# A change to a kernel

A Trainium2 kernel in raw Bass. Each change is traced through the code before it is run; then its result is given, and at the end why.

## The inputs

From the reference program:

~~~python
D_MODEL = 1024
BATCH = 1
SEQ = 512
DEPTH = 1
DEC_BATCH = 8
DEC_SEQ = 8
PAST_LEN = 1024
PAGE_SIZE = 128
POOL_WIDTH = D_MODEL // 2
POOL_WINDOWS = (2, 4, 8, 16)
POOL_GROUPS = len(POOL_WINDOWS)
POOL_GROUP_WIDTH = POOL_WIDTH // POOL_GROUPS
POOL_STATE = max(POOL_WINDOWS) - 1
HEAD_DIM = 64
N_HEADS = (D_MODEL - POOL_WIDTH) // HEAD_DIM
N_KV = 2
REP = N_HEADS // N_KV
NSA_WIDTH = N_HEADS * HEAD_DIM
KV_WIDTH = N_KV * HEAD_DIM
L_CMP = 32
STRIDE = 16
L_SEL = 64
TOP_N = 16
WINDOW = 512
N_BUCKETS = 32
MAX_DIST = 128
D_FF = ((8 * D_MODEL // 3 + 127) // 128) * 128
IN_WIDTH = POOL_WIDTH + NSA_WIDTH + 6 * KV_WIDTH + 3 * N_HEADS
ALPHA = (2.0 * DEPTH) ** 0.25
BETA = (8.0 * DEPTH) ** -0.25
Q_BLOCK = 64
LN_EPS = 1e-5
NEG = -1e30
kernel_name = "hymba_pool_nsa_macaron_decode_step"
~~~

The reference program's inputs, by name, type and shape:

~~~text
x_prompt: float32 [1, 512, 1024]
x_sample: float32 [8, 8, 1024]
c_prompt: float32 [1, 1024]
c_sample: float32 [8, 1024]
cache_k_cmp: float32 [1, 80, 128, 2, 64]
cache_v_cmp: float32 [1, 80, 128, 2, 64]
cache_k_slc: float32 [1, 80, 128, 2, 64]
cache_v_slc: float32 [1, 80, 128, 2, 64]
page_table: int32 [8, 8]
state_k_win: float32 [1, 8, 512, 2, 64]
state_v_win: float32 [1, 8, 512, 2, 64]
state_pool: float32 [1, 8, 15, 512]
w_ada: float32 [1, 1024, 9216]
b_ada: float32 [1, 9216]
ln_gain: float32 [1, 3, 1024]
ln_bias: float32 [1, 3, 1024]
w_ffn1_in: float32 [1, 1024, 5632]
w_ffn1_out: float32 [1, 2816, 1024]
w_ffn2_in: float32 [1, 1024, 5632]
w_ffn2_out: float32 [1, 2816, 1024]
w_in: float32 [1, 1024, 1816]
w_phi_k1: float32 [1, 2048, 64]
w_phi_k2: float32 [1, 64, 64]
w_phi_v1: float32 [1, 2048, 64]
w_phi_v2: float32 [1, 64, 64]
cmp_pos: float32 [1, 32, 64]
w_pool: float32 [1, 4, 128, 128]
pool_scale: float32 [1, 512]
w_out: float32 [1, 1024, 1024]
rel_bias: float32 [8, 32]
~~~

## The kernel

This version passes the check below. Parts that the changes do not touch are left out, as marked.

~~~python
from contextlib import ExitStack
import numpy as np
import concourse.bass as bass
from concourse import mybir
F32 = mybir.dt.float32
F32R = mybir.dt.float32r
I32 = mybir.dt.int32
ALU = mybir.AluOpType
ACT = mybir.ActivationFunctionType
AX = mybir.AxisListType
P = 128
D = 1024
KT = D // P
TP = 512
NB = 8
NI = 8
TS = NB * NI
# ... lines 18 to 23 stand in the diff
PAST, PAGE = 1024, 128
NPG = PAST // PAGE
WIN = 512
LC, STR = 32, 16
CP = (TP - LC) // STR + 1
# ... lines 29 to 33 left out
ALPHA = 2.0 ** 0.25
# ... lines 35 to 38 left out
QSC = -(DH ** -0.5)
EOFF = 128
BTW = EOFF + PAST + NI
# ... lines 42 to 50 stand in the diff
    CH0[_n], SL0[_n] = _c, tuple(_s)
    _c, _s = _c + _k, [_s[0] + _a, _s[1] + _b]
NCHUNK = _c
PV_BADA, PV_G, PV_B, PV_PS = 0, 72, 96, 120
PV_N = 124
SHIFT = (0, 24, 48)
SCALE = (8, 32, 56)
GATE = (16, 40, 64)
ACOL = 256
ADA_PRE, ADA_IN, ADA_OUT = 8, FT, 36 - 8 - FT
# ... lines 61 to 66 left out
def build(nc, x_prompt, x_sample, c_prompt, c_sample, cache_k_cmp, cache_v_cmp, cache_k_slc, cache_v_slc,
# ... lines 68 to 73 left out
    with ExitStack() as ctx:
        def sb(name, shape, dt=F32, where=ctx):
            return where.enter_context(nc.sbuf_tensor(name, shape, dt))
        def sem(name):
            return ctx.enter_context(nc.semaphore(name))
        XT = sb("XT", [P, KT, T])
        RAW = sb("RAW", [P, 2, WCH])
        WH = sb("WH", [P, 2, WCH], F32R)
        WL = sb("WL", [P, 2, WCH], F32R)
        AW = sb("AW", [P, 2, WCH])
        ADA = sb("ADA", [P, 72, NC])
        PV = sb("PV", [P, PV_N])
        CT = sb("CT", [P, KT, 32])
        SEL = sb("SEL", [P, NC])
        IDN = sb("IDN", [P, P])
        ONE = sb("ONE", [P, P])
        EPSC = sb("EPSC", [P, 1])
        IX = sb("IX", [1, NB * NPG], I32)
        T2 = sb("T2", [P, 2, T])
        RSUM = sb("RSUM", [P, P])
        COV = sb("COV", [P, NBLK])
        JV = sb("JV", [P, NBLK - 3])
# ... lines 96 to 101 stand in the diff
        HH = sb("HH", [P, FT, T], F32R, over)
        HL = sb("HL", [P, FT, T], F32R, over)
        over.close()
        AR2N, AR1N = 2 * KT * T, 2 * FT * T
        AR2 = sb("AR2", [P, AR2N])
        AR1 = sb("AR1", [P, AR1N])
# ... lines 108 to 120 left out
        ps = ctx.enter_context(nc.psum_tensor("ps", [P, 8, 512], F32))
# ... lines 122 to 126 left out
        chunk_mm = sem("chunk_mm")
        slot_free = [sem("slot_free0"), sem("slot_free1")]
# ... lines 129 to 143 left out
        ct_ready = sem("ct_ready")
        pv_t = sem("pv_t")
        x_t = sem("x_t")
# ... lines 147 to 159 stand in the diff
        us_ready = sem("us_ready")
# ... lines 161 to 170 stand in the diff
            return ap.rearrange("p (h t) -> p h t", h=2)
        def tile_at(tensor, m):
            return tensor[:, ds(m, 1), :].rearrange("p a (h t) -> p (a h) t", h=2)
        def load_chunk(sp, n, slot, parts):
            sp.wait_ge(split_done, n + 1)
            for dst, src in parts:
                sp.dma_start(dst, src).then_inc(raw_full[slot], 16)
# ... lines 178 to 191 left out
        def lo(dve, n, slot):
            dve.wait_ge(hi_done, n + 1)
            nc.vector.tensor_tensor(WL[:, slot, :], RAW[:, slot, :], WH[:, slot, :].bitcast(F32),
                                    ALU.subtract).then_inc(split_done, 1)
        def first_pair(pe, ph, made):
            pe.wait_ge(split_done, CH0[ph] + 1 + 3)
            for s in range(2):
                pe.wait_ge(slot_free[s], SL0[ph][s] + 1)
            for k in range(KT):
                pe.wait_ge(u_split, made + k + 1)
                for s in range(2):
                    w = (CH0[ph] + s) % 2
                    for q, (W, R) in enumerate(((WH, UH), (WH, UL), (WL, UH))):
                        for h in range(2):
                            mm = nc.tensor.matmul(ps[:, 2 * s + h, 0:HT], W[:, w, k * P:(k + 1) * P],
                                                  R[:, k, h * HT:(h + 1) * HT], start=(k == 0 and q == 0),
# ... lines 208 to 216 stand in the diff
                    for h in range(2):
                        mm = nc.tensor.matmul(ps[:, 2 * uslot + h, 0:HT], W[:, wslot, k * P:(k + 1) * P],
                                              R[:, k0 + k, h * HT:(h + 1) * HT],
                                              start=(first and k == 0 and q == 0),
                                              stop=(last and k == nk - 1 and q == 2))
            mm.then_inc(chunk_mm, 1)
        def next_chunk(ph, j):
            names = [q[0] for q in PHASES if q[1]]
            sizes = {q[0]: q[1] for q in PHASES}
            if j + 1 < sizes[ph]:
                return ph, j + 1
            i = names.index(ph) + 1
            return (names[i], 0) if i < len(names) else None
        def split_args(ph, j, it=None, per=0):
            n = CH0[ph] + j
            slot = n % 2
            k = (j - (slot - CH0[ph]) % 2) // 2
            full = landed(ph, slot, k)
            if it is not None:
                n = n + it * per
                full = full + it * (16 * DMAS[ph] * (per // 2))
            return n, slot, full
        AFTER = ("ffn1_in", "w_in", "ffn2_in")
        UCNT = (0, 1, 3)
        def mod_dve(m, i):
            buf = T2[:, m % 2, :]
# ... lines 243 to 252 left out
            nc.vector.tensor_tensor(us, us, sh, ALU.add).then_inc(u32_ready, 1)
        def mod_lo(dve, m, i):
            dve.wait_ge(uh_done, KT * UCNT[i] + m + 1)
            nc.vector.tensor_tensor(UL[:, m, :], T2[:, m % 2, :], UH[:, m, :].bitcast(F32),
                                    ALU.subtract).then_inc(u_split, 1)
# ... lines 258 to 329 stand in the diff
                xs = XT[:, m, TP:T].rearrange("p (b t) -> p b t", b=NB)
                us = T2[:, m % 2, TP:T].rearrange("p (b t) -> p b t", b=NB)
                sc = ADA[:, SCALE[mod] + m, 1:NC].unsqueeze(2).to_broadcast([P, NB, NI])
                sh = ADA[:, SHIFT[mod] + m, 1:NC].unsqueeze(2).to_broadcast([P, NB, NI])
# ... lines 334 to 342 stand in the diff
            buf = T2[:, 0, :]
            nc.vector.tensor_tensor(buf[:, 0:HT].unsqueeze(1), ps[:, 2 * s:2 * s + 1, 0:HT],
                                    g[:, :, 0:1].to_broadcast([P, 1, HT]), ALU.mult)
            nc.vector.tensor_tensor(buf[:, HT:TP].unsqueeze(1), ps[:, 2 * s + 1:2 * s + 2, 0:TP - HT],
                                    g[:, :, 0:1].to_broadcast([P, 1, TP - HT]), ALU.mult)
            nc.vector.tensor_tensor(buf[:, TP:T].rearrange("p (b t) -> p b t", b=NB),
                                    ps[:, 2 * s + 1, TP - HT:HT].rearrange("p (b t) -> p b t", b=NB),
                                    g[:, 0, 1:NC].unsqueeze(2).to_broadcast([P, NB, NI]),
                                    ALU.mult).then_inc(slot_free[s], 1)
            nc.vector.drain()
            nc.vector.scalar_tensor_tensor(out=XT[:, ds(m, 1), :], in0=XT[:, ds(m, 1), :], scalar=ALPHA,
                                           in1=buf.unsqueeze(1), op0=ALU.mult, op1=ALU.add)
            nc.vector.drain()
            nc.vector.tensor_tensor(RS[:, :].unsqueeze(1), RS[:, :].unsqueeze(1), XT[:, ds(m, 1), :], ALU.add)
        def ffn_pe(pe, i):
# ... lines 358 to 376 left out
            pe.wait_ge(hl_done, FT * i + 1)
            def out_body(it, ada):
                for s in range(2):
                    pe.wait_ge(slot_free[s], SL0[b][s] + 1 + it)
                    k0 = 0
                    n = it * 2 + (s + ADA_PRE + ADA_IN)
                    for c, nk in enumerate(OUTK):
                        j = 3 * s + c
                        product(pe, CH0[b] + it * 6 + j, (CH0[b] + j) % 2, s, k0, nk, HH, HL, c == 0, c == 2)
                        k0 += nk
                        if ada and c < 2:
# ... lines 388 to 398 stand in the diff
                in_act(act, i, a, 0, j, split_args(a, j + 1) if j else None)
            with act.Fori(1, FT // 2 - 1) as it:
                for j in range(4):
                    in_act(act, i, a, it, j, split_args(a, j + 1, it, 4))
# ... lines 403 to 407 left out
            with act.Fori(0, KT // 2 - 1) as it:
                for j in range(6):
                    hi(act, *split_args(b, j + 1, it, 6))
                    if i == 1 and j % 3 == 1:
                        ada_copy(act, it * 2 + (j // 3 + ADA_PRE + ADA_IN), j // 3, 1)
            for j in range(6):
# ... lines 414 to 419 stand in the diff
            if i == 1 and j == 2:
                ada_copy(act, it * 2 + ADA_PRE, 0, 1)
            f = it * 2 + j // 2
            if j % 2 == 0:
                act.wait_ge(chunk_mm, CH0[a] + it * 4 + (j + 3))
                nc.scalar.activation(tok2(MU[:, :]), psv(0), ACT.Silu).then_inc(slot_free[0], 1)
            else:
                act.wait_ge(slot_free[1], SL0[a][1] + 2 + it * 2 + j // 2)
                nc.scalar.activation(HH[:, ds(f, 1), :], T2[:, 0, :].unsqueeze(1), ACT.Copy).then_inc(hh_done, 1)
# ... lines 429 to 442 left out
        def ffn_dve(dve, i):
# ... lines 444 to 457 left out
            if i == 2:
                dve.wait_ge(ln_out, 2 * KT)
            def out_body(it, nxts):
                for s in range(2):
                    for c in range(3):
                        nx = nxts(3 * s + c)
                        if nx:
                            lo(dve, nx[0], nx[1])
                    residual(dve, it * 2 + s, s, 0 if i == 1 else 2, CH0[b] + it * 6 + (3 * s + 2 + 3))
# ... lines 467 to 478 stand in the diff
            w2v = w2[0].rearrange("(k p) n -> p k n", p=P)
            with sp.Fori(0, FT // 2) as it:
                for j in range(4):
                    slot = (CH0[a] + j) % 2
                    col = (it * 2 + j // 2) * P + (j % 2) * FF
# ... lines 484 to 487 left out
            def out_body(it, ada):
                for j in range(6):
                    slot = (CH0[b] + j) % 2
                    c = j % 3
                    k0, nk = sum(OUTK[:c]), OUTK[c]
                    load_chunk(sp, CH0[b] + it * 6 + j, slot,
                               [(RAW[:, slot, 0:nk * P].rearrange("p (k n) -> p k n", k=nk),
                                 w2v[:, k0:k0 + nk, ds((it * 2 + j // 3) * P, P)])])
                    if ada and j % 3 < 2:
                        ada_load(sp, it * 2 + (j // 3 + ADA_PRE + ADA_IN), j % 3)
# ... lines 498 to 507 left out
        def ada_part(pe, n, odd, half, pre=None):
            if half == 0:
                pe.wait_ge(ada_s, n + 1)
            if pre is None:
                pe.wait_ge(ada_full[half], (n - ADA_PRE) * 16 + 16)
                src = AW[:, half, :]
            else:
                pe.wait_ge(apre_full[n], 16)
                src = pre[:, half * 4 * ACOL:(half + 1) * 4 * ACOL]
# ... lines 517 to 553 left out
        def ada_evac_out(dve):
            dve.wait_ge(ada_sum, 2 + ADA_PRE + 1 + ADA_IN + ADA_OUT)
            ada_evac(2 * (ADA_PRE + ADA_IN), 5, 0, 2 * ADA_OUT)
            nc.vector.tensor_scalar(ADA[:, SCALE[2]:SCALE[2] + 8, :], ADA[:, SCALE[2]:SCALE[2] + 8, :], 1.0, None, ALU.add)
            nc.vector.tensor_scalar(ADA[:, GATE[2]:GATE[2] + 8, :], ADA[:, GATE[2]:GATE[2] + 8, :], 0.5, None, ALU.mult)
            nc.vector.drain()
            ada_fold(2)
# ... lines 561 to 565 left out
        QT = v1["QT"].rearrange("p (m t) -> p m t", m=15)
        NAT = v1["NAT"].rearrange("p (t n) -> p t n", t=5)
        NATP = v1["PX"][:, 0:1024].rearrange("p (t n) -> p t n", t=2)
        MKC, MVC, MKS, MVS, MKW, MVW, MG = 8, 9, 10, 11, 12, 13, 14
# ... lines 570 to 573 left out
        def win_parts(slot, c0, c1):
            wv = w_in[0].rearrange("(k p) n -> p k n", p=P)
            dst = RAW[:, slot, :].rearrange("p (k n) -> p k n", k=KT)
            return [(dst[:, :, 0:64], wv[:, :, c0]), (dst[:, :, 64:128], wv[:, :, c1])]
        NATG = []
# ... lines 579 to 583 left out
        def attn_sp(sp):
# ... lines 585 to 611 left out
            dst = RAW[:, slot, :].rearrange("p (k n) -> p k n", k=KT)
# ... lines 613 to 616 left out
            def out_load(q, j):
                slot = (n0 + j) % 2
                cols = ds((q + j) * P, P)
                dst = RAW[:, slot, :].rearrange("p (k n) -> p k n", k=KT)
# ... lines 621 to 666 left out
        def attn_pool(pool):
# ... lines 668 to 704 left out
            A_, B_ = PX[:, 0:528], PX[:, 528:1056]
            C_ = PX[:, 1056:1240].rearrange("p (b t) -> p b t", b=NB)
            D_ = PX[:, 1240:1424].rearrange("p (b t) -> p b t", b=NB)
# ... lines 708 to 713 left out
            for g, w in enumerate(POOLW):
# ... lines 715 to 718 left out
                cur, nxt, cs_, ns_ = A_, B_, C_, D_
# ... lines 720 to 766 left out
        def nat_pe(pe, k0, k1):
            for k in range(k0, k1):
                t, tiles, dst = NATG[k]
# ... lines 770 to 775 left out
        def nat_act(act, k0, k1):
            for k in range(k0, k1, 2):
                t, tiles, dst = NATG[k]
# ... lines 779 to 781 left out
        def nat_dve(dve, k0, k1):
            for k in range(k0 + 1, k1, 2):
                t, tiles, dst = NATG[k]
# ... lines 785 to 787 left out
        def attn_pe(pe):
# ... lines 789 to 909 left out
            def turn_keys(it):
                pe.wait_ge(ksn_full, it * 256 + 256)
                pe.wait_ge(kwn_full, it * 32 + 32)
                for k in range(6):
                    pe.wait_ge(sk_a, it * 6 + (k + 1))
                    for j in range(4):
                        src = KSN[:, k // 2, 4 * (k % 2) + j, :] if k < 4 else KWN[:, k - 4, j, :]
                        mm = nc.tensor.transpose(ps[:, 4 + k % 2, j * P:(j + 1) * P], src, IDN[:, :])
                    mm.then_inc(sk_t, 1)
            def pair_pe(it, last):
# ... lines 920 to 981 left out
                nc.tensor.transpose(ps[:, 6, 256:384], OW[:, :], IDN[:, :]).then_inc(so_t, 1)
            turn_keys(0)
            with pe.Fori(0, 3) as it:
# ... lines 985 to 995 stand in the diff
                act.wait_ge(chunk_mm, n + 3)
                dst = QT[:, ds(m, 1), :].rearrange("p a (h t) -> p (a h) t", h=2)
                nc.scalar.activation(dst, psv(s), ACT.Copy, scale=scale).then_inc(slot_free[s], 1)
# ... lines 999 to 1009 left out
            act.wait_ge(chunk_mm, CH0[a] + 14 + 3)
            nc.scalar.activation(tok2(QT[0:24, MG, :]), ps[0:24, 0:2, 0:HT], ACT.Sigmoid).then_inc(slot_free[0], 1)
# ... lines 1012 to 1045 left out
            with act.Fori(0, REP) as it:
                for i in range(16):
# ... lines 1048 to 1052 left out
                    if i % 2 == 1:
                        k = i - 1
                        nk = (item(k)[1] + 1) * P
# ... lines 1056 to 1061 left out
            for g in range(4):
                act.wait_ge(pm_mm, g + 1)
                b = 4 + 2 * (g % 2)
                nc.scalar.activation(tok2(QT[:, g, :]), ps[:, b:b + 2, 0:HT], ACT.Copy,
                                     scale=PV[:, PV_PS + g:PV_PS + g + 1]).then_inc(pm_done, 1)
            def keys(it):
                act.wait_ge(ss_mm, it + 1)
                for k in range(6):
                    act.wait_ge(sk_t, it * 6 + (k + 7))
                    dst = KTS[:, k // 2, 512 * (k % 2):512 * (k % 2) + 512] if k < 4 else KTW[:, k - 4, 0:512]
# ... lines 1072 to 1107 left out
            act.wait_ge(pm_done, 4)
            act.wait_ge(kv_out, 16 * KV_STORES)
            for m in range(KT):
# ... lines 1111 to 1116 stand in the diff
                n, slot, _f = split_args(*next_chunk(a, j))
                lo(dve, n, slot)
            dve.wait_ge(win_done, 15)
# ... lines 1120 to 1135 left out
            for t in range(4):
                n, m0 = 8 * t + 7, 384 - P * t + 31
# ... lines 1138 to 1167 left out
            with dve.Fori(0, REP) as it:
# ... lines 1169 to 1177 left out
                def evac(i):
                    nk = (item(i)[1] + 1) * P
# ... lines 1180 to 1211 left out
            with dve.Fori(0, 4) as it:
# ... lines 1213 to 1267 left out
                nc.vector.tensor_tensor(OW[:, 0:DH], OW[:, 0:DH], SO[:, 2], ALU.add).then_inc(ow_ready, 1)
                nc.vector.drain()
            for m in range(KT):
                dve.wait_ge(uh_done, KT * 2 + m + 1)
                nc.vector.tensor_tensor(UL[:, m, :], QT[:, m, :], UH[:, m, :].bitcast(F32), ALU.subtract).then_inc(u_split, 1)
            nc.vector.memset(RS[:, :], 0.0)
            nc.vector.drain()
            dve.wait_ge(ln_out, KT)
# ... lines 1276 to 1284 stand in the diff
        W2K, W2V, POSN, HG = (v2[k] for k in ("W2K", "W2V", "POSN", "HG"))
        WPHI = AW[:, :, :].rearrange("p v (l n) -> p v l n", l=LP)
        PG = AR1[:, 15 * T:15 * T + 2 * NB * PAST].rearrange("p (s j n) -> p s j n", s=2 * NB, j=NPG // 2)
        oPM = 15 * T + NB * PAST - 4 * LP * 32
        PM = AR1[:, oPM:oPM + 4 * LP * 32].rearrange("p (v g l n) -> p v g l n", v=2, g=NG, l=LP)
# ... lines 1290 to 1292 left out
        KSN = v3["KSN"].rearrange("p (b j n) -> p b j n", b=2, j=NPG)
        KWN = v3["KWN"].rearrange("p (b j n) -> p b j n", b=2, j=4)
        VWN = v3["VWN"].rearrange("p (b j n) -> p b j n", b=2, j=4)
        KTS = v3["KTS"].rearrange("p (b t) -> p b t", b=2)
        KTW = v3["KTW"].rearrange("p (b t) -> p b t", b=2)
# ... lines 1298 to 1326 left out
        BV = MU[:, 144:146]
# ... lines 1328 to 1340 left out
        pconv = sem("pconv")
        hg_ready = sem("hg_ready")
        cmp2 = sem("cmp2")
# ... lines 1344 to 1350 stand in the diff
        wpl_in = sem("wpl_in")
        pm_mm, pm_done = sem("pm_mm"), sem("pm_done")
        cs_mm, cx_ready, cp_ready, ct2_ready = sem("cs_mm"), sem("cx_ready"), sem("cp_ready"), sem("ct2_ready")
# ... lines 1354 to 1428 left out
        def prompt_blocks(eng, kv):
            for g in range(NG):
                for q in range(2):
                    src = QT[64 * g:64 * g + 64, MKC + kv, :]
                    src = bass.AP(src.tensor, src.offset + q, [list(src.ap[0]), [2, LP], [STR, CP]])
                    dst = PM[64 * q:64 * q + 64, kv, g, :, 0:CP]
# ... lines 1435 to 1443 left out
        def compress_evac(eng, kv, q):
            for b in range(NB):
# ... lines 1446 to 1448 left out
                for g in range(NG):
                    dst = KT8[64 * q:64 * q + 64, g, b]
                    src = ps[64 * g:64 * g + 64, 2 * (b % 2) + q, :].rearrange("p (j l) -> p l j", l=8)
# ... lines 1452 to 1463 left out
        def compress_gelu(act, kv):
# ... lines 1465 to 1471 left out
            nc.scalar.activation(HG[:, NB * CS:NB * CS + CP], ps[:, 6 + kv, 0:CP], ACT.Gelu_apprx_tanh,
                                 bias=BV[:, kv:kv + 1]).then_inc(hg_ready, 1)
        block = ctx.enter_context(nc.Block())
        @block.sync
        def _(sp):
            sp.dma_start(CN[0:1, :], c_prompt).then_inc(c_in, 16)
            sp.dma_start(CN[1:NC, :], c_sample).then_inc(c_in, 16)
            for at, src in ((PV_BADA, b_ada[0].rearrange("(t p) -> t p", p=P)),
# ... lines 1480 to 1482 left out
                sp.dma_start(PVN[at:at + src.shape[0], :], src).then_inc(vec_in, 16)
            for t in range(4):
                sp.dma_start(XN[:, t, :], x_prompt[0, t * P:(t + 1) * P, :]).then_inc(x_in, 16)
            sp.dma_start(XN[0:TS, 4, :], x_sample.rearrange("b t n -> (b t) n")).then_inc(x_in, 16)
            sp.dma_start(TAB[0:NH, :], rel_bias).then_inc(tab_in, 16)
            sp.dma_start(IX[:, :], page_table.rearrange("(a b) n -> a (b n)", a=1)).then_inc(ix_in, 16)
            for n in range(ADA_PRE):
                sp.dma_start(APRE[n].rearrange("p (k n) -> p k n", k=KT),
                             wav[:, :, n * ACOL:(n + 1) * ACOL]).then_inc(apre_full[n], 16)
# ... lines 1492 to 1503 stand in the diff
            nc.gpsimd.memset(IDN[:, :], 0.0)
            nc.gpsimd.memset(CT[:, :, :], 0.0)
            nc.gpsimd.memset(SEL[:, :], 0.0)
            nc.gpsimd.memset(ONE[:, :], 1.0)
# ... lines 1508 to 1539 left out
            for dst, top in ((BT, BTW - EOFF), (BW, WIN)):
                nc.gpsimd.tensor_copy(dst[0:NH, EOFF:EOFF + ex], TAB[0:NH, 0:ex])
                for b in range(ex, NBKT):
                    lo_, hi_ = runs[b], min(runs[b + 1], top)
                    last = nc.gpsimd.tensor_copy(dst[0:NH, EOFF + lo_:EOFF + hi_],
                                                 TAB[0:NH, b:b + 1].to_broadcast([NH, hi_ - lo_]))
            last.then_inc(bt_ready, 1)
# ... lines 1547 to 1549 left out
            for g in range(2):
                pool.sem_inc(added[g], 1)
# ... lines 1552 to 1557 stand in the diff
            act.sem_inc(ada_s, 2)
            act.sem_inc(sk_a, 2)
            act.sem_inc(so_a, 1)
            act.wait_ge(c_in, 32)
            nc.scalar.activation(CSL[0:NC, :], CN[0:NC, :], ACT.Silu).then_inc(c_silu, 1)
            act.wait_ge(c_t, 1)
            act.wait_ge(consts, 1)
            nc.scalar.activation(CT[:, :, 0:NC], ps[:, 6, 0:KT * NC].rearrange("p (k c) -> p k c", c=NC),
                                 ACT.Copy).then_inc(ct_ready, 1)
            for f in range(KT):
# ... lines 1568 to 1570 left out
                nc.scalar.activation(XT[:, f, TP:T], ps[:, 2 * s + 1, 0:TS], ACT.Copy).then_inc(slot_free[s], 1)
# ... lines 1572 to 1580 left out
            ln_act(act, 0, 1)
            attn_act(act)
# ... lines 1583 to 1592 stand in the diff
            pe.sem_inc(ada_mm, 2)
            pe.sem_inc(ada_sum, 2)
            pe.sem_inc(s_mm, 1)
            pe.sem_inc(t_done, 4)
            pe.sem_inc(av_done, 2)
            pe.sem_inc(sk_t, 6)
            pe.sem_inc(ss_mm, 1)
            pe.sem_inc(sav_done, 1)
# ... lines 1601 to 1606 left out
            nc.tensor.transpose(ps[:, 4, 0:PV_N], PVN[0:PV_N, :], IDN[0:PV_N, 0:PV_N]).then_inc(pv_t, 1)
# ... lines 1608 to 1628 left out
            ln_pe(pe, 2)
            for s in range(2):
# ... lines 1631 to 1650 stand in the diff
            dve.sem_inc(hl_done, 1)
            dve.sem_inc(kt_d, 2)
            dve.sem_inc(x_ready, 4)
            dve.sem_inc(comb[0], 1)
            dve.sem_inc(comb[1], 1)
            dve.sem_inc(sx_slc, 1)
            dve.sem_inc(so_comb, 1)
            dve.sem_inc(slot_free[0], 1)
            dve.sem_inc(slot_free[1], 1)
# ... lines 1660 to 1666 left out
            dve.wait_ge(slot_free[0], 5)
            dve.wait_ge(slot_free[1], 5)
# ... lines 1669 to 1676 left out
            ln_dve(dve, 0, 1)
            attn_dve(dve)
# ... lines 1679 to 1688 stand in the diff
        'cmp_pos', 'w_pool', 'pool_scale', 'w_out', 'rel_bias']
_KVP, _KVS, _KVW = (1, 1, TP, NG, DH), (1, NB, NI, NG, DH), (1, NB, WIN, NG, DH)
_OUTS = [((1, TP, D), 'float32'), ((NB, NI, D), 'float32')] + [(_KVP, 'float32')] * 6 + [((1, 1, PST, 512), 'float32')] \
# ... lines 1692 to 1709 left out
~~~

## The check

Each version is built for the chip and then run in the instruction-level simulator with its race detector on. The run must end, and the outputs must be finite and agree with the reference within bounds. A version can fail by a data race, a semaphore race, a deadlock, NaN or inf, wrong values, a read of memory that it has not written, or a refusal by the build. The simulator fills memory that was never written with NaN and refuses most reads of bytes that still belong to an earlier tile. The race detector takes semaphore waits and drains, with what follows from them, as order. Queue order serves between TensorE's matmuls and transposes, except in the row-tile case below; on another engine it does not order a compute instruction's write after an earlier compute instruction's read, whatever the distance. It also counts as data races, when nothing orders them, two engines on one PSUM bank and 32-partition quadrant, reads included; two matmuls from different row tiles of one tiling mode into one bank and quadrant; and two Pool instructions in which different Q7 cores both read or both write the same 16 partitions, the cores being counted from each operand's start partition. A wait on an engine's compute instruction covers its earlier compute instructions. Most reads of SBUF or PSUM bytes last written under another tensor's name are refused, padding included.

## Change 1, to the kernel above

~~~diff
--- before.py
+++ after.py
@@ -18,6 +18,7 @@
 T = TP + TS
 HT = T // 2
 NC = 1 + NB
+TT, NT = 96, T // 96
 FF = 2816
 FT = FF // P
 NH, NG, REP, DH = 8, 2, 4, 64
@@ -42,9 +43,9 @@
 BWW = EOFF + WIN + NI
 WCH = KT * P
 OUTK = (8, 7, 7)
-PHASES = [("setup", 0, 4, 4), ("ffn1_in", 2 * FT, FT, FT), ("ffn1_out", 3 * KT, 4, 4), ("ln0", 0, 1, 1),
-          ("w_in", 15, 8, 7), ("w_out", 8, 4, 4), ("ln1", 0, 1, 1), ("ffn2_in", 2 * FT, FT, FT),
-          ("ffn2_out", 3 * KT, 4, 4), ("ln2", 0, 1, 1), ("y", 0, 3, 2)]
+PHASES = [("setup", 0, 4, 4), ("ffn1_in", 2 * FT, FT, FT), ("ffn1_out", 3 * KT, 4, 4), ("ln0", 0, 1, 0),
+          ("w_in", 15, 8, 7), ("w_out", 8, 4, 4), ("ln1", 0, 1, 0), ("ffn2_in", 2 * FT, FT, FT),
+          ("ffn2_out", 3 * KT, 4, 4), ("ln2", 0, 1, 0), ("y", 0, 3, 2)]
 CH0, SL0 = {}, {}
 _c, _s = 0, [0, 0]
 for _n, _k, _a, _b in PHASES:
@@ -96,6 +97,7 @@
         RCN = sb("RCN", [P, PST])
         MU = sb("MU", [P, T])
         RS = sb("RS", [P, T])
+        STT = sb("STT", [TT, 9 * NT])
         over = ExitStack()
         UH = sb("UH", [P, KT, T], F32R, over)
         UL = sb("UL", [P, KT, T], F32R, over)
@@ -147,13 +149,15 @@
         ada_ready = sem("ada_ready")
         bt_ready = sem("bt_ready")
         bt_out = sem("bt_out")
-        sum_ready = sem("sum_ready")
-        stat_mm = sem("stat_mm")
+        stat_in, stat_mm = sem("stat_in"), sem("stat_mm")
+        PIVOT_SUM, PIVOT, Z_SUM, Z_LAST, MEAN, RSTD = (lambda i, q=q: 6 * i + q + 1 for q in range(6))
+        PIVOT_MM, PIVOT_BC, PART_MM, ZLAST_MM, SQLAST_MM, MEAN_BC, RSTD_BC = (lambda i, q=q: 7 * i + q + 1 for q in range(7))
+        dev_ready = sem("dev_ready")
+        sq_ready = sem("sq_ready")
+        sq_summed = sem("sq_summed")
+        var_ready, sd_ready = sem("var_ready"), sem("sd_ready")
+        mu_copied = sem("mu_copied")
         centered = sem("centered")
-        sq_ready = sem("sq_ready")
-        sq_added = sem("sq_added")
-        var_mm = sem("var_mm")
-        sd_ready = sem("sd_ready")
         normed = sem("normed")
         ln_out = sem("ln_out")
         u32_ready = sem("u32_ready")
@@ -161,10 +165,20 @@
         xn_read = sem("xn_read")
         uh_done = sem("uh_done")
         u_split = sem("u_split")
-        y_t = sem("y_t")
+        y_t = [sem("y_t0"), sem("y_t1")]
         y_a, y_d = sem("y_a"), sem("y_d")
         y_out = sem("y_out")
         YN = AR1[:, 0:5 * D].rearrange("p (t n) -> p t n", t=5)
+        def y_bank(t, half):
+            return ((0, 1, 2, 3, 2), (6, 7, 0, 1, 3))[half][t]
+        def y_evac(eng, t, half):
+            n = P if t < 4 else TS
+            eng.wait_ge(y_t[half], t + 1)
+            dst, src = YN[0:n, t, half * 512:half * 512 + 512], ps[0:n, y_bank(t, half), :]
+            if eng is nc.scalar:
+                nc.scalar.activation(dst, src, ACT.Copy).then_inc(y_a, 1)
+            else:
+                nc.vector.tensor_copy(dst, src).then_inc(y_d, 1)
         def psv(s):
             return ps[:, 2 * s:2 * s + 2, 0:HT]
         def tok2(ap):
@@ -208,9 +222,11 @@
                                                   stop=(k == KT - 1 and q == 2))
                     if k == KT - 1:
                         mm.then_inc(chunk_mm, 1)
-        def product(pe, n, wslot, uslot, k0, nk, RH, RL, first, last, made=None):
+        def product(pe, n, wslot, uslot, k0, nk, RH, RL, first, last, made=None, hook=None):
             pe.wait_ge(split_done, n + 3)
             for k in range(nk):
+                if hook is not None and k == 6:
+                    hook()
                 if made is not None:
                     pe.wait_ge(u_split, made + k + 1)
                 for q, (W, R) in enumerate(((WH, RH), (WH, RL), (WL, RH))):
@@ -258,72 +274,143 @@
         def mod_hi(act, m, i):
             act.wait_ge(u32_ready, KT * i + m + 1)
             nc.scalar.activation(UH[:, m, :], T2[:, m % 2, :], ACT.Copy).then_inc(uh_done, 1)
-        SQ = AR2[:, 0:KT * T].rearrange("p (m t) -> p m t", m=KT)
+        SQA = AR2[:, 0:KT * T].rearrange("p (m t) -> p m t", m=KT)
+        SQB = AR1[:, AR1N - KT * T:AR1N].rearrange("p (m t) -> p m t", m=KT)
+        SQS = (SQA, SQB, SQA)
+        PIV, ZA, QA, MUS, DEV, REST, VAR, SDV, RSV = (STT[:, q * NT:(q + 1) * NT] for q in range(9))
+        BMU, BRS = ps[:, 6:8, 0:HT], ps[:, 4:6, 0:HT]
+        OWN = 4
+        def token_sums(src, bank, col):
+            for j in range(NT):
+                mm = nc.tensor.matmul(ps[0:TT, bank, col + j:col + j + 1], src[:, j * TT:(j + 1) * TT], ONE[:, 0:1],
+                                      start=True, stop=True)
+            return mm
+        def token_spread(stat, bank):
+            for j in range(NT):
+                mm = nc.tensor.matmul(ps[:, bank + j // 3, (j % 3) * TT:(j % 3 + 1) * TT],
+                                      stat[:, j:j + 1].to_broadcast([TT, P]), IDN[0:TT, 0:TT], start=True, stop=True)
+            return mm
+        def pivot_sums(pe, i):
+            pe.wait_ge(stat_in, PIVOT_SUM(i))
+            token_sums(RS, 4, 0).then_inc(stat_mm, 1)
+        def pivot_spread(pe, i):
+            pe.wait_ge(stat_in, PIVOT(i))
+            token_spread(PIV, 6).then_inc(stat_mm, 1)
+        def part_sums(pe, i):
+            pe.wait_ge(stat_in, Z_SUM(i))
+            token_sums(RS, 4, 0)
         def ln_pe(pe, i):
-            s0, s1 = SL0[f"ln{i}"]
-            pe.wait_ge(sum_ready, i + 1)
-            pe.wait_ge(slot_free[0], s0 + 1)
-            for h in range(2):
-                mm = nc.tensor.matmul(ps[:, h, 0:HT], ONE[:, :], RS[:, h * HT:(h + 1) * HT], start=True, stop=True)
-            mm.then_inc(stat_mm, 1)
-            pe.wait_ge(slot_free[1], s1 + 1)
-            for m in range(0, KT, 2):
-                pe.wait_ge(sq_added, (KT * i + m) // 2 + 1)
-                for h in range(2):
-                    mm = nc.tensor.matmul(ps[:, 2 + h, 0:HT], ONE[:, :], SQ[:, m, h * HT:(h + 1) * HT],
-                                          start=(m == 0), stop=(m == KT - 2))
-            mm.then_inc(var_mm, 1)
-        def add_squares(dve, i, m):
-            dve.wait_ge(sq_ready, KT * i + m + 2)
-            nc.vector.tensor_tensor(SQ[:, m, :], SQ[:, m, :], SQ[:, m + 1, :], ALU.add).then_inc(sq_added, 1)
+            pe.wait_ge(sq_summed, i + 1)
+            token_sums(SQS[i][:, 0, :], 4, NT).then_inc(stat_mm, 1)
+            pe.wait_ge(stat_in, Z_LAST(i))
+            token_sums(XT[:, KT - 1, :], 5, 0).then_inc(stat_mm, 1)
+            pe.wait_ge(slot_free[0], SL0[f"ln{i}"][0] + 1)
+            pe.wait_ge(sq_ready, KT * (i + 1))
+            token_sums(SQS[i][:, KT - 1, :], 0, 0).then_inc(stat_mm, 1)
+            pe.wait_ge(stat_in, MEAN(i))
+            token_spread(MUS, 6).then_inc(stat_mm, 1)
+            pe.wait_ge(stat_in, RSTD(i))
+            token_spread(RSV, 4).then_inc(stat_mm, 1)
+        def pivot_dve(dve, i, tiles):
+            dve.wait_ge(stat_mm, PIVOT_MM(i))
+            nc.vector.tensor_scalar(PIV, ps[0:TT, 4, 0:NT], 1.0 / (tiles * P), None, ALU.mult).then_inc(stat_in, 1)
+        def deviations(dve, i, m0, m1):
+            dve.wait_ge(stat_mm, PIVOT_BC(i))
+            for m in range(m0, m1):
+                nc.vector.tensor_tensor(tok2(SQS[i][:, m, :]), tok2(XT[:, m, :]), BMU, ALU.subtract).then_inc(dev_ready, 1)
+        def squares(act, i, m0, m1):
+            for m in range(m0, m1):
+                act.wait_ge(dev_ready, KT * i + m + 1)
+                nc.scalar.activation(SQS[i][:, m, :], SQS[i][:, m, :], ACT.Square).then_inc(sq_ready, 1)
+        def residual_last(dve, i, gate, count):
+            dve.wait_ge(chunk_mm, count)
+            g, z, buf = ADA[:, GATE[gate] + KT - 1, :], XT[:, KT - 1, :], T2[:, 0, 0:TS]
+            nc.vector.tensor_tensor(buf.rearrange("p (b t) -> p b t", b=NB),
+                                    ps[:, 3, TP - HT:HT].rearrange("p (b t) -> p b t", b=NB),
+                                    g[:, 1:NC].unsqueeze(2).to_broadcast([P, NB, NI]), ALU.mult)
+            nc.vector.scalar_tensor_tensor(out=z[:, 0:HT], in0=ps[:, 2, 0:HT], scalar=g[:, 0:1], in1=z[:, 0:HT],
+                                           op0=ALU.mult, op1=ALU.add)
+            nc.vector.scalar_tensor_tensor(out=z[:, HT:TP], in0=ps[:, 3, 0:TP - HT], scalar=g[:, 0:1], in1=z[:, HT:TP],
+                                           op0=ALU.mult, op1=ALU.add).then_inc(slot_free[1], 1)
+            nc.vector.drain()
+            nc.vector.tensor_tensor(z[:, TP:T], z[:, TP:T], buf, ALU.add).then_inc(stat_in, 1)
+            nc.vector.drain()
+            deviations(dve, i, KT - 1, KT)
         def ln_dve(dve, i, mod):
-            dve.wait_ge(stat_mm, i + 1)
-            nc.vector.tensor_scalar(tok2(MU[:, :]), psv(0), 1.0 / D, None, ALU.mult).then_inc(slot_free[0], 1)
-            nc.vector.drain()
-            for m in range(KT):
-                nc.vector.tensor_tensor(XT[:, m, :], XT[:, m, :], MU[:, :], ALU.subtract).then_inc(centered, 1)
-                if m % 2 == 1 and m > 1:
-                    add_squares(dve, i, m - 3)
-            add_squares(dve, i, KT - 2)
+            dve.wait_ge(stat_mm, PART_MM(i))
+            nc.vector.tensor_scalar(STT[:, NT:3 * NT], ps[0:TT, 4, 0:2 * NT], 1.0 / D, None, ALU.mult)
+            nc.vector.drain()
+            dve.wait_ge(stat_mm, ZLAST_MM(i))
+            nc.vector.scalar_tensor_tensor(out=MUS, in0=ps[0:TT, 5, 0:NT], scalar=1.0 / D, in1=ZA,
+                                           op0=ALU.mult, op1=ALU.add).then_inc(stat_in, 1)
+            nc.vector.drain()
+            nc.vector.tensor_tensor(DEV, MUS, PIV, ALU.subtract)
+            nc.vector.drain()
+            nc.vector.tensor_tensor(REST, DEV, DEV, ALU.mult)
+            nc.vector.drain()
+            nc.vector.tensor_tensor(REST, QA, REST, ALU.subtract)
+            nc.vector.drain()
+            dve.wait_ge(stat_mm, SQLAST_MM(i))
+            nc.vector.scalar_tensor_tensor(out=VAR, in0=ps[0:TT, 0, 0:NT], scalar=1.0 / D, in1=REST,
+                                           op0=ALU.mult, op1=ALU.add).then_inc(var_ready, 1)
+            nc.vector.drain()
+            dve.sem_inc(slot_free[0], 1)
+            dve.wait_ge(sd_ready, i + 1)
+            nc.vector.reciprocal(RSV, SDV).then_inc(stat_in, 1)
             if mod is not None:
                 lo(dve, *split_args(AFTER[mod], 1)[:2])
-            for h in range(2):
-                dve.wait_ge(sd_ready, 2 * i + h + 1)
-                r = nc.vector.reciprocal(RS[:, h * HT:(h + 1) * HT], MU[:, h * HT:(h + 1) * HT])
-            r.then_inc(slot_free[1], 1)
+            def center(m):
+                if m < OWN:
+                    nc.vector.tensor_tensor(XT[:, m, :], XT[:, m, :], MU[:, :], ALU.subtract)
+            dve.wait_ge(mu_copied, i + 1)
+            center(0)
+            center(1)
+            dve.wait_ge(stat_mm, RSTD_BC(i))
             nc.vector.drain()
             for m in range(KT + 1):
                 if m < KT:
-                    nc.vector.tensor_tensor(XT[:, m, :], XT[:, m, :], RS[:, :], ALU.mult).then_inc(normed, 1)
+                    if m >= OWN:
+                        dve.wait_ge(centered, (KT - OWN) * i + m - OWN + 1)
+                    nc.vector.tensor_tensor(tok2(XT[:, m, :]), tok2(XT[:, m, :]), BRS, ALU.mult).then_inc(normed, 1)
+                    if m + 2 < OWN:
+                        center(m + 2)
                 if mod is not None and m >= 1:
                     mod_lo(dve, m - 1, mod)
         def ln_act(act, i, mod):
-            for m in range(KT):
-                act.wait_ge(centered, KT * i + m + 1)
-                nc.scalar.activation(SQ[:, m, :], XT[:, m, :], ACT.Square).then_inc(sq_ready, 1)
+            squares(act, i, KT - 1, KT)
             if mod is not None:
                 hi(act, *split_args(AFTER[mod], 1))
-            act.wait_ge(var_mm, i + 1)
-            for h in range(2):
-                nc.scalar.activation(MU[:, h * HT:(h + 1) * HT], ps[:, 2 + h, 0:HT], ACT.Sqrt, bias=EPSC[:, :],
-                                     scale=1.0 / D).then_inc(sd_ready, 1)
+            act.wait_ge(var_ready, i + 1)
+            nc.scalar.activation(SDV, VAR, ACT.Sqrt, bias=EPSC[0:TT, :]).then_inc(sd_ready, 1)
+            act.wait_ge(stat_mm, MEAN_BC(i))
+            nc.scalar.activation(tok2(MU[:, :]), BMU, ACT.Copy).then_inc(mu_copied, 1)
             for m in range(KT):
                 act.wait_ge(normed, KT * i + m + 1)
                 if mod is None:
                     nc.scalar.activation(XT[:, m, :], XT[:, m, :], ACT.Identity,
                                          bias=PV[:, PV_B + 8 * i + m:PV_B + 8 * i + m + 1],
                                          scale=PV[:, PV_G + 8 * i + m:PV_G + 8 * i + m + 1]).then_inc(ln_out, 1)
+                    if m == KT // 2:
+                        y_evac(act, 0, 0)
+                        y_evac(act, 1, 0)
                     continue
                 if m >= 2:
                     act.wait_ge(u_split, KT * UCNT[mod] + m - 1)
-                for out in (T2[:, m % 2, 0:TP], UH[:, m, 0:TP]):
-                    a = nc.scalar.activation(out, XT[:, m, 0:TP], ACT.Identity, bias=ADA[:, SHIFT[mod] + m, 0:1],
-                                             scale=ADA[:, SCALE[mod] + m, 0:1])
-                a.then_inc(xn_read, 1)
-                act.wait_ge(us_ready, KT * i + m + 1)
-                nc.scalar.activation(UH[:, m, TP:T], T2[:, m % 2, TP:T], ACT.Copy).then_inc(uh_done, 1)
+                nc.scalar.activation(T2[:, m % 2, 0:TP], XT[:, m, 0:TP], ACT.Identity, bias=ADA[:, SHIFT[mod] + m, 0:1],
+                                     scale=ADA[:, SCALE[mod] + m, 0:1]).then_inc(xn_read, 1)
+                act.wait_ge(us_ready, KT * (mod - 1) + m + 1)
+                act.wait_ge(xn_read, KT * (mod - 1) + m + 1)
+                nc.scalar.activation(UH[:, m, :], T2[:, m % 2, :], ACT.Copy).then_inc(uh_done, 1)
         def ln_pool(pool, i, mod):
-            for m in range(KT):
+            sq = SQS[i]
+            for m in range(1, KT - 1):
+                pool.wait_ge(sq_ready, KT * i + m + 1)
+                pool.drain()
+                a = nc.gpsimd.tensor_tensor(sq[:, 0, :], sq[:, 0, :], sq[:, m, :], ALU.add)
+            a.then_inc(sq_summed, 1)
+            def center(m):
+                nc.gpsimd.tensor_tensor(XT[:, m, :], XT[:, m, :], MU[:, :], ALU.subtract).then_inc(centered, 1)
+            def modulated(m):
                 pool.wait_ge(normed, KT * i + m + 1)
                 if m >= 2:
                     pool.wait_ge(u_split, KT * UCNT[mod] + m - 1)
@@ -334,9 +421,18 @@
                 nc.gpsimd.tensor_tensor(us, xs, sc, ALU.mult)
                 pool.drain()
                 nc.gpsimd.tensor_tensor(us, us, sh, ALU.add).then_inc(us_ready, 1)
-                pool.wait_ge(xn_read, KT * i + m + 1)
-                nc.gpsimd.tensor_scalar(XT[:, m, :], XT[:, m, :], PV[:, PV_G + 8 * i + m:PV_G + 8 * i + m + 1],
-                                        PV[:, PV_B + 8 * i + m:PV_B + 8 * i + m + 1], ALU.mult, ALU.add).then_inc(ln_out, 1)
+            pool.wait_ge(mu_copied, i + 1)
+            center(OWN)
+            for m in range(KT):
+                if mod is not None:
+                    modulated(m)
+                if 1 <= m < KT - OWN:
+                    center(OWN + m)
+            if mod is not None:
+                for m in range(KT):
+                    pool.wait_ge(xn_read, KT * (mod - 1) + m + 1)
+                    nc.gpsimd.tensor_scalar(XT[:, m, :], XT[:, m, :], PV[:, PV_G + 8 * i + m:PV_G + 8 * i + m + 1],
+                                            PV[:, PV_B + 8 * i + m:PV_B + 8 * i + m + 1], ALU.mult, ALU.add).then_inc(ln_out, 1)
         def residual(dve, m, s, gate, count):
             dve.wait_ge(chunk_mm, count)
             g = ADA[:, ds(m + GATE[gate], 1), :]
@@ -388,11 +484,23 @@
                             ada_part(pe, n, s, c)
                     if ada:
                         ada_add(pe, n, s, 5, it * (4 * NC) + s * 2 * NC)
-            if i == 1:
-                with pe.Fori(0, ADA_OUT // 2) as it:
-                    out_body(it, True)
-            with pe.Fori(ADA_OUT // 2 if i == 1 else 0, KT // 2) as it:
-                out_body(it, False)
+            assert ADA_OUT // 2 == KT // 2 - 1
+            with pe.Fori(0, KT // 2 - 1) as it:
+                out_body(it, i == 1)
+            it = KT // 2 - 1
+            for s in range(2):
+                pe.wait_ge(slot_free[s], SL0[b][s] + 1 + it)
+                k0 = 0
+                for c, nk in enumerate(OUTK):
+                    j = 3 * s + c
+                    product(pe, CH0[b] + it * 6 + j, (CH0[b] + j) % 2, s, k0, nk, HH, HL, c == 0, c == 2)
+                    k0 += nk
+                    if j == 0:
+                        pivot_sums(pe, 2 * i - 2)
+                    elif j == 1:
+                        pivot_spread(pe, 2 * i - 2)
+                    elif j == 4:
+                        part_sums(pe, 2 * i - 2)
         def ffn_act(act, i):
             a, b = f"ffn{i}_in", f"ffn{i}_out"
             for j in range(4):
@@ -414,6 +522,10 @@
                 nxt = next_chunk(b, 6 * (KT // 2 - 1) + j)
                 if nxt:
                     hi(act, *split_args(*nxt))
+                if j == 2:
+                    squares(act, 2 * i - 2, 0, 4)
+                elif j == 3:
+                    squares(act, 2 * i - 2, 4, KT - 1)
         def in_act(act, i, a, it, j, nxt):
             if nxt:
                 hi(act, *nxt)
@@ -467,12 +579,27 @@
                 nc.vector.drain()
             with dve.Fori(0, KT // 2 - 1) as it:
                 out_body(it, lambda j: split_args(b, j + 1, it, 6))
-            out_body(KT // 2 - 1, lambda j: (lambda q: split_args(*q) if q else None)(
-                next_chunk(b, 6 * (KT // 2 - 1) + j)))
-            nc.vector.drain()
-            dve.sem_inc(sum_ready, 1)
-            if i == 1:
-                ada_evac_out(dve)
+            nc.vector.drain()
+            dve.sem_inc(stat_in, 1)
+            it, q = KT // 2 - 1, 2 * i - 2
+            for j in range(6):
+                nxt = next_chunk(b, 6 * it + j)
+                if nxt:
+                    lo(dve, *split_args(*nxt)[:2])
+                if j == 0:
+                    if i == 1:
+                        ada_evac_out(dve)
+                    pivot_dve(dve, q, KT - 2)
+                elif j == 2:
+                    deviations(dve, q, 0, 4)
+                    residual(dve, KT - 2, 0, 0 if i == 1 else 2, CH0[b] + it * 6 + (2 + 3))
+                    nc.vector.drain()
+                    dve.sem_inc(stat_in, 1)
+                elif j == 3:
+                    deviations(dve, q, 4, KT - 1)
+                    nc.vector.tensor_scalar(XT[:, KT - 1, :], XT[:, KT - 1, :], ALPHA, None, ALU.mult)
+                    nc.vector.drain()
+            residual_last(dve, q, 0 if i == 1 else 2, CH0[b] + it * 6 + (5 + 3))
         def ffn_sp(sp, i, w1, w2):
             a, b = f"ffn{i}_in", f"ffn{i}_out"
             w1v = w1[0].rearrange("(k p) n -> p k n", p=P)
@@ -985,11 +1112,14 @@
                 pair_pe(it, False)
             pair_pe(3, True)
             a = "w_out"
-            with pe.Fori(0, 4) as it:
-                for j in range(2):
-                    pe.wait_ge(slot_free[j], SL0[a][j] + 1 + it)
-                    product(pe, it * 2 + (CH0[a] + j), (CH0[a] + j) % 2, j, 0, KT, UH, UL, True, True,
-                            made=2 * KT if j == 0 else None)
+            for j in range(KT):
+                s = j % 2
+                pe.wait_ge(slot_free[s], SL0[a][s] + 1 + j // 2)
+                hook = {4: pivot_sums, 7: part_sums}.get(j)
+                product(pe, CH0[a] + j, (CH0[a] + j) % 2, s, 0, KT, UH, UL, True, True, made=2 * KT if j == 0 else None,
+                        hook=hook and (lambda: hook(pe, 1)))
+                if j == 4:
+                    pivot_spread(pe, 1)
         def attn_act(act):
             a = "w_in"
             def evac(m, s, scale, n):
@@ -1111,6 +1241,8 @@
                 nc.scalar.activation(UH[:, m, :], QT[:, m, :], ACT.Copy).then_inc(uh_done, 1)
             for j in range(8):
                 hi(act, *split_args(*next_chunk("w_out", j)))
+                if j >= 5:
+                    squares(act, 1, 3 * j - 15, min(3 * j - 12, KT - 1))
         def attn_dve(dve):
             a = "w_in"
             for j in range(1, 15):
@@ -1276,9 +1408,19 @@
             for j in range(8):
                 n, slot, _f = split_args(*next_chunk("w_out", j))
                 lo(dve, n, slot)
+                if j == 4:
+                    pivot_dve(dve, 1, 4)
+                elif j >= 5:
+                    deviations(dve, 1, 3 * j - 15, min(3 * j - 12, KT - 1))
+                if j == KT - 1:
+                    nc.vector.tensor_scalar(XT[:, j, :], XT[:, j, :], ALPHA, None, ALU.mult)
+                    nc.vector.drain()
+                    residual_last(dve, 1, 1, CH0["w_out"] + j + 3)
+                    continue
                 residual(dve, j, j % 2, 1, CH0["w_out"] + j + 3)
-            nc.vector.drain()
-            dve.sem_inc(sum_ready, 1)
+                if j in (3, KT - 2):
+                    nc.vector.drain()
+                    dve.sem_inc(stat_in, 1)
         v2 = carve(AR2, AR2N, [("KT8", NB * PAST), ("W2K", P), ("W2V", P), ("POSN", P), ("HG", 536)])
         LP = LC // 2
         KT8 = v2["KT8"].rearrange("p (g b l j) -> p g b l j", g=NG, b=NB, l=8)
@@ -1344,7 +1486,6 @@
         kc_ready, vc_ready = sem("kc_ready"), sem("vc_ready")
         gs_in, sb_in = sem("gs_in"), sem("sb_in")
         rev_done = sem("rev_done")
-        cb_ready = sem("cb_ready")
         gn_t, gn_ready = sem("gn_t"), sem("gn_ready")
         spn_in, spn_t, exs_ready = sem("spn_in"), sem("spn_t"), sem("exs_ready")
         pooled = sem("pooled")
@@ -1492,12 +1633,13 @@
             ffn_sp(sp, 1, w_ffn1_in, w_ffn1_out)
             attn_sp(sp)
             ffn_sp(sp, 2, w_ffn2_in, w_ffn2_out)
-            for t in range(5):
-                sp.wait_ge(y_a, t + 1)
-                sp.wait_ge(y_d, t + 1)
+            for t, half, done, count in ((0, 0, y_a, 1), (1, 0, y_a, 2), (2, 0, y_d, 1), (3, 0, y_d, 2), (4, 0, y_d, 3),
+                                         (0, 1, y_a, 3), (1, 1, y_d, 4), (2, 1, y_a, 4), (3, 1, y_d, 5), (4, 1, y_a, 5)):
+                sp.wait_ge(done, count)
                 dst = y_p[0, t * P:(t + 1) * P, :] if t < 4 else y_s.rearrange("b t n -> (b t) n")
-                sp.dma_start(dst, YN[0:P if t < 4 else TS, t, :]).then_inc(y_out, 16)
-            sp.wait_ge(y_out, 5 * 16)
+                sp.dma_start(dst[:, half * 512:half * 512 + 512],
+                             YN[0:P if t < 4 else TS, t, half * 512:half * 512 + 512]).then_inc(y_out, 16)
+            sp.wait_ge(y_out, 10 * 16)
             final_waits(sp)
         @block.gpsimd
         def _(pool):
@@ -1552,6 +1694,7 @@
             ln_pool(pool, 0, 1)
             attn_pool(pool)
             ln_pool(pool, 1, 2)
+            ln_pool(pool, 2, None)
         @block.scalar
         def _(act):
             act.sem_inc(kt_a, 2)
@@ -1583,10 +1726,8 @@
             ln_act(act, 1, 2)
             ffn_act(act, 2)
             ln_act(act, 2, None)
-            for t in range(5):
-                n = P if t < 4 else TS
-                act.wait_ge(y_t, t + 1)
-                nc.scalar.activation(YN[0:n, t, 0:512], ps[0:n, 2 * t % 8, :], ACT.Copy).then_inc(y_a, 1)
+            for t in (0, 2, 4):
+                y_evac(act, t, 1)
         @block.tensor
         def _(pe):
             pe.sem_inc(chunk_mm, 2)
@@ -1631,20 +1772,24 @@
                 pe.wait_ge(slot_free[s], SL0["y"][s] + 1)
             def y_tile(t, m):
                 n = P if t < 4 else TS
-                return nc.tensor.transpose(ps[0:n, 2 * t % 8 + m // 4, (m % 4) * P:(m % 4 + 1) * P],
+                return nc.tensor.transpose(ps[0:n, y_bank(t, m // 4), (m % 4) * P:(m % 4 + 1) * P],
                                            XT[:, m, t * P:t * P + n], IDN[:, :])
-            for m in range(KT - 1):
+            for m in range(KT):
                 pe.wait_ge(ln_out, 2 * KT + m + 1)
                 for t in range(4):
-                    y_tile(t, m)
-            pe.wait_ge(ln_out, 3 * KT)
-            for t in range(4):
-                y_tile(t, KT - 1).then_inc(y_t, 1)
-            pe.wait_ge(y_a, 1)
+                    if m == 4 and t >= 2:
+                        pe.wait_ge(y_a, t - 1)
+                    mm = y_tile(t, m)
+                    if m % 4 == 3:
+                        mm.then_inc(y_t[m // 4], 1)
             pe.wait_ge(y_d, 1)
-            for m in range(KT):
-                mm = y_tile(4, m)
-            mm.then_inc(y_t, 1)
+            for k in range(4):
+                mm = y_tile(4, k)
+            mm.then_inc(y_t[0], 1)
+            pe.wait_ge(y_d, 2)
+            for k in range(4, KT):
+                mm = y_tile(4, k)
+            mm.then_inc(y_t[1], 1)
         @block.vector
         def _(dve):
             dve.sem_inc(split_done, 2)
@@ -1679,10 +1824,8 @@
             ln_dve(dve, 1, 2)
             ffn_dve(dve, 2)
             ln_dve(dve, 2, None)
-            for t in range(5):
-                n = P if t < 4 else TS
-                dve.wait_ge(y_t, t + 1)
-                nc.vector.tensor_copy(YN[0:n, t, 512:D], ps[0:n, 2 * t % 8 + 1, :]).then_inc(y_d, 1)
+            for t, half in ((2, 0), (3, 0), (4, 0), (1, 1), (3, 1)):
+                y_evac(dve, t, half)
 _INS = ['x_prompt', 'x_sample', 'c_prompt', 'c_sample', 'cache_k_cmp', 'cache_v_cmp', 'cache_k_slc', 'cache_v_slc',
         'page_table', 'state_k_win', 'state_v_win', 'state_pool', 'w_ada', 'b_ada', 'ln_gain', 'ln_bias',
         'w_ffn1_in', 'w_ffn1_out', 'w_ffn2_in', 'w_ffn2_out', 'w_in', 'w_phi_k1', 'w_phi_k2', 'w_phi_v1', 'w_phi_v2',
~~~

### Trace

1. Hunks in order.
- `TT, NT = 96, 6`; `ln*` phases drop their slot-1 count.
- New `STT` [96, 54]; semaphores `stat_in`, `dev_ready`, `sq_summed`, `var_ready`, `mu_copied`, two `y_t`.
- `y_bank`, `y_evac`; a `hook` in `product`.
- Layer norm rewritten: `token_sums` (banks 4, 5, 0), `token_spread` (banks 6-7, 4-5), `SQA`/`SQB`, `residual_last`, centering split between DVE and Pool.
- Last `ffn_out` trip peeled on PE; `w_out` unrolled on PE.
- `cb_ready` removed; ten output DMAs; `ln_pool(pool, 2, None)`; new y transposes.

2. `stat_in` per norm: after the `Fori` (1), `pivot_dve` (2), after `residual(KT-2)` (3), `residual_last` (4), `MUS` (5), `reciprocal` (6). That matches `6*i+q+1`; norm 1 gets 1 and 3 from `j in (3, KT - 2)`. `stat_mm`: `pivot_sums`, `pivot_spread`, then five in `ln_pe`; `part_sums` carries none and is covered by `PART_MM`. Seven, matching.

3. Does the peeled trip deadlock? `product(n)` needs `split_done` n+3, the increment from `lo(n)`. With chunks 18..23: DVE issues `lo(19)` before `pivot_dve`; PE runs product 18, `pivot_sums`, product 19, `pivot_spread` (needs PIVOT). DVE j=2 issues `lo(21)` before `deviations` and the residual waiting on chunk 20. ACT issues `hi(21)` before `squares(0,4)`, `hi(22)` before `squares(4,7)`. DVE j=3 does `lo(22)` then `deviations(4,7)`, releasing ACT for `hi(23)`. `part_sums` needs Z_SUM, given at j=2. Every wait has an earlier producer. In `w_out`, the hook at j=4 needs `residual(3)`, which needs chunk 3 only; j=7 needs `residual(6)`. Closed.

4. Counts of other semaphores. `slot_free[1]` loses the `ln` increment and the `PHASES` entry together; `residual_last` gives the fourth slot-1 increment. `xn_read` and `us_ready` are incremented only for mod 1 and 2, hence `KT*(mod-1)`, equal to `KT*i` there. `centered` gains 4 per norm: m=4, then 5, 6, 7. Pool `center(5)` follows `modulated(1)`, needing `normed` 2 only; `center(7)` follows `modulated(3)`, needing `u_split` from `mod_lo(1)`, issued on DVE at loop m=2, before the wait at m=4. No cycle.

5. PSUM banks in the norm. Bank 4: `pivot_dve` reads, `part_sums` writes after Z_SUM, an increment behind a drain. `token_sums(..., 4, NT)` is read after `PART_MM`. Banks 4-5 are rewritten by `token_spread(RSV, 4)` after RSTD, a later DVE instruction than both reads. Banks 6-7: `token_spread(MUS, 6)` waits MEAN, later on DVE than the last `deviations`. Bank 0: `slot_free[0]` wait covers `residual(6)`; the DVE read precedes `drain` and `sem_inc(slot_free[0])`. All `start=True, stop=True` matmuls overwrite, so cleared bits do no harm. For i=1 of the FFN, bank 5 holds ada sums; `ada_evac_out` runs on DVE before Z_LAST, ahead of the bank 5 write. `ada_part`'s banks are in lines left out. Row tiles: `token_spread` has K=96 from partition 0, the same row position as the others.

6. Same-engine neighbours on DVE. `pivot_dve` writes `PIV`; `DEV` reads it after drains. `deviations(0,4)` reads `XT` rows and writes `SQ`; the residual of m=6 touches other rows. `deviations(4,7)` reads `XT[:,6]` after the drain at j=2. In `w_out`, `residual` writes `T2[:,0]`, which the previous residual read before its second drain. `deviations` at j=5 reads rows 0-2, j=6 rows 3-5: `residual(5)` drains after its `XT` write. The `RS` add of `residual(j)` is not followed by a drain for j=4, 5, but the next residual drains before its own add. Does `residual(4)` write `RS` while `pivot_sums` reads it? `pivot_dve` waits `PIVOT_MM` first. `residual_last` writes `buf` after drains.

7. Centering order in `ln_dve`. `center(0)`, `center(1)`, then drain. Loop m=0: normalise row 0, `center(2)`. m=1: normalise row 1, `center(3)`, `mod_lo(0)` waiting `uh_done`. m=2: `tensor_tensor(XT[:,2], XT[:,2], BRS)` reads and rewrites the row `center(2)` wrote, and `center` carries no increment and no drain follows. Is any wait a cover? For mod 1 and 2: before m=2, `mod_lo(0)` waits `uh_done` for row 0, which follows ACT's wait `normed` ≥ 1, the row-0 normalise. That covers DVE instructions up to it; `center(2)` is later. Pool's `us_ready` likewise follows `normed` 1 only. Before m=3, `mod_lo(1)` covers `normed` 2, which covers `center(2)` but not `center(3)`. For mod None no wait exists at all. So a read after write and a write after write on DVE stand with only queue order: `center(2)` to the row-2 normalise has two instructions between (row-1 normalise, `center(3)`) plus `mod_lo`. The Trainium skill, "VectorE: DVE Perf Modes", says a same-engine read after write is stale without a semaphore, and that one intervening DVE op removes it. The check's statement denies queue order for a write after an earlier read, at any distance. The row-2 normalise writes `XT[:,2]`, and `center(2)` read `XT[:,2]` in place. That is a write after an earlier read on DVE with no wait or drain between them. The passing version drained between centering and normalising, and waits on `sq_ready` covered it too. A data race follows from the printed lines, unless the read-after-write dependence at distance is taken as order for the whole pair, which the statement leaves open.

8. Pool. The `sq[:,0]` adds drain each trip. `center(OWN)` reads `XT[:,4]` and `MU` after `mu_copied`, which follows MEAN and so all residuals. All operands start at partition 0, so each core keeps its own partitions. The final `tensor_scalar` on `XT[:,m]` waits `xn_read`; Pool's own read `xs` drained. DVE `deviations` reads precede MEAN. Ordered.

9. ACT. `activation(T2...)` then `xn_read` wait, then the `UH` copy: self-wait present. `MU` copy against the earlier `Silu` and its DVE readers: covered through MEAN. `SQA` aliases `UH`: the `UH` writes follow `normed`, after all square sums. `SQB` in the tail of `AR1` avoids `UH`, which `w_out` still reads; `15*T` = 8640 < 25344−4608 = 20736, so `QT` is clear; the other attention users are in part unseen. `YN` overlays `HH` region after the last product.

10. Outputs. Half 0 uses banks 0-3; half 1 t=0,1 uses banks 6, 7, free after `mu_copied` precedes `ln_out`; t=2,3 reuse banks 0, 1 after `y_a` 1, 2. ACT evacuates them at m=4 after `ln_out` 5; PE waits there: `y_t[0]` came at m=3. Tile 4 uses banks 2, 3 after `y_d` 1, 2. SP counts match order: `y_a` (0,0),(1,0),(0,1),(2,1),(4,1); `y_d` (2,0),(3,0),(4,0),(1,1),(3,1). Banks 4-5 stay untouched while DVE reads `BRS`.

11. Values. Variance is mean (z−p)² − (μ−p)², exact for any pivot. `ALPHA` is applied before `residual_last`. The stride-0 stationary operand in `token_spread`: the Trainium skill does not say it is refused.

12. Weighing. Counts, banks and aliasing close. The open point is step 7: in-place `center(2)` and `center(3)` followed by an in-place normalise with no drain or covering wait, present on every schedule in the first norm. The forecast is a data race on `XT[:,2]`; the residual chance is that distance orders the pair.

Verdict before the run: it fails with a data race (chance of passing: 42 in 100).

### Result

The version failed with a data race.

~~~text
RaceCondition: Single-core race (core 0)
READ(XT) without proper synchronization with prior op WRITE(XT) which is DVE instruction #222, but this READ is only synchronized with DVE instructions through #221.
Prior Instruction I-8802 : DVE TensorTensor out=[dt.float32@XT_set+1152:[[4608, 128], [1, 576]]] in=[dt.float32@XT_set+1152:[[4608, 128], [1, 576]], dt.float32@MU_set:[[576, 128], [1, 576]]] op=AluOpType.subtract 
Current Instruction I-8807 : DVE TensorTensor out=[dt.float32@XT_set+1152:[[4608, 128], [1, 576]]] in=[dt.float32@XT_set+1152:[[4608, 128], [1, 576]], dt.float32@ps_set+2048:[[4096, 128], [512, 2], [1, 288]]] op=AluOpType.mult  update:S[normed]++1
~~~

## Trying a fix

Step 7 already found it: offset 1152 in `XT` is row 2 (2 x 576). Instruction I-8802, DVE #222, is `center(2)`; I-8807 is the row-2 multiply by `BRS`, synchronized only through #221. A drain must separate them, and rows 3 likewise, which share the slip.

~~~diff
--- before.py
+++ after.py
@@ -375,4 +375,5 @@
                     if m + 2 < OWN:
                         center(m + 2)
+                        nc.vector.drain()
                 if mod is not None and m >= 1:
                     mod_lo(dve, m - 1, mod)
~~~

The drain after `center(2)` precedes the row-2 multiply, and the one after `center(3)` precedes the row-3 multiply, in all three norms. Rows 0 and 1 keep their earlier drain, and rows 4 to 7 their `centered` waits. No count, bank or byte moves, and a DVE drain waits on no other engine. What remains is a second fault hidden later, in norm 1, where lines are left out, or in the output transposes; the counts and banks recounted there close. Chance of passing: 85 in 100.

The patched version passed the check.

The pass confirms the cause and that no second fault hid behind it in the simulator; the patched version was not run on a chip. The drains cure rows 2 and 3, each completing its centering before the multiply that reads it. The drain after `center(3)` alone would cover both rows, because `center(2)` and `center(3)` both come before the row-2 multiply; the first drain orders more than is needed.

## Why change 1 failed

The rule that decides is in the message: a DVE read of what an earlier DVE instruction wrote needs a wait or drain covering that write; the row-1 multiply, `center(3)` and `mod_lo(0)` between the two gave no order here. Before the change, the drain after centering and the wait on `sd_ready`, which follows every square, covered all rows.

The Trainium skill, "VectorE: DVE Perf Modes", reports stale reads between consecutive DVE ops and says one intervening op removed them, so likely only the checker objects to this pair.

The trace in hindsight. Step 7 decided it and named the right pair. It rested the race on "a write after an earlier read on DVE", which the pair also is; the message reports the read after a write, which step 7 names too but leaves in doubt. The doubt of steps 7 and 12, that distance might order the pair, is settled for this pair in the check: it did not.

Step 5 (`ada_part` banks) and step 9 (`SQB` users) rested in part on left-out lines, and step 11 left the stride-0 operand open. The patched version's pass in the simulator finds no fault in them.

To carry over. When an in-place DVE write is moved into a loop past the drain that used to follow it, check that a drain or a wait covering that exact instruction stands before the next read of the same row. Do not count on a few instructions in between as order for the race detector.
